# A change to a kernel

A Trainium2 kernel in raw Bass for eight cores. Each change is traced through the code before it is run; then its result is given, and at the end why.

## The inputs

From the reference program:

~~~python
D_MODEL = 2048
BATCH = 4
SEQ = 2048
DEPTH = 1
N_HEADS = 16
HEAD_DIM = 128
N_KV_GROUPS = 4
HEADS_PER_GROUP = N_HEADS // N_KV_GROUPS
ATTN_WIDTH = N_HEADS * HEAD_DIM
KV_WIDTH = N_KV_GROUPS * HEAD_DIM
CMP_BLOCK = 32
CMP_STRIDE = 16
CMP_HIDDEN = 256
SEL_BLOCK = 64
SEL_TOP_N = 8
SEL_QUERY_CHUNK = 64
WINDOW = 512
WIN_QBLOCK = 128
SCALE = HEAD_DIM ** -0.5
CONV_WIDTH = D_MODEL
CONV_K = 3
N_BRANCHES = 2
RMS_EPS = 1e-6
NEG_INF = -1e30
FORCED_SCORE = 1e4
IN_SPLIT_SIZES = (ATTN_WIDTH,
                  KV_WIDTH, KV_WIDTH,
                  KV_WIDTH, KV_WIDTH,
                  KV_WIDTH, KV_WIDTH,
                  3 * N_HEADS,
                  ATTN_WIDTH,
                  CONV_WIDTH, CONV_WIDTH, CONV_WIDTH,
                  CONV_WIDTH,
                  N_BRANCHES * D_MODEL)
N_IN = sum(IN_SPLIT_SIZES)
def setup_inputs(seed: int = 0) -> dict:
    key = jax.random.key(seed)
    ks = jax.random.split(key, 17)
    f32 = jnp.float32
    L = DEPTH
    nrm = lambda k, shape, fan: jax.random.normal(k, shape, f32) * (fan ** -0.5)
    return {
        "x": jax.random.normal(ks[0], (BATCH, SEQ, D_MODEL), f32),
        "norm_g": 1.0 + 0.02 * jax.random.normal(ks[1], (L, D_MODEL), f32),
        "w_in": nrm(ks[2], (L, D_MODEL, N_IN), D_MODEL),
        "b_in": 0.02 * jax.random.normal(ks[3], (L, N_IN), f32),
        "cmp_pe_k": 0.1 * jax.random.normal(ks[4], (L, CMP_BLOCK, HEAD_DIM), f32),
        "cmp_w1_k": nrm(ks[5], (L, CMP_BLOCK * HEAD_DIM, CMP_HIDDEN), CMP_BLOCK * HEAD_DIM),
        "cmp_w2_k": nrm(ks[6], (L, CMP_HIDDEN, HEAD_DIM), CMP_HIDDEN),
        "cmp_pe_v": 0.1 * jax.random.normal(ks[7], (L, CMP_BLOCK, HEAD_DIM), f32),
        "cmp_w1_v": nrm(ks[8], (L, CMP_BLOCK * HEAD_DIM, CMP_HIDDEN), CMP_BLOCK * HEAD_DIM),
        "cmp_w2_v": nrm(ks[9], (L, CMP_HIDDEN, HEAD_DIM), CMP_HIDDEN),
        "conv_w": nrm(ks[10], (L, CONV_K, CONV_WIDTH), CONV_K),
        "conv_b": 0.02 * jax.random.normal(ks[11], (L, CONV_WIDTH), f32),
        "p_attn": nrm(ks[12], (L, ATTN_WIDTH, D_MODEL), ATTN_WIDTH),
        "p_conv": nrm(ks[13], (L, CONV_WIDTH, D_MODEL), CONV_WIDTH),
        "w_o": nrm(ks[14], (L, D_MODEL, D_MODEL), D_MODEL),
        "final_g": 1.0 + 0.02 * jax.random.normal(ks[15], (D_MODEL,), f32),
    }
~~~

## The kernel

This version passes the check below. Parts that the changes do not touch are left out, as marked.

~~~python
import contextlib
import itertools
from collections import namedtuple
import numpy as np
import concourse.bass as bass
import concourse.mybir as mybir
from concourse.bass_utils import run_bass_kernel_spmd
F32 = mybir.dt.float32
BF16 = mybir.dt.bfloat16
AF = mybir.ActivationFunctionType
ALU = mybir.AluOpType
AX = mybir.AxisListType
D = 2048
S = 2048
OWN = 1024
N_IN = 19504
SCALE = 128 ** -0.5
NEG = -30000.0
EPS = 1e-6
OFF = dict(q=0, kc=2048, vc=2560, ks=3072, vs=3584, kw=4096, vw=4608, gn=5120, za=5168,
           u=7216, cc=9264, cb=11312, zc=13360, gm0=15408, gm1=17456)
FMSEG = [("q", 16), ("kc", 4), ("vc", 4), ("ks", 4), ("kw", 4), ("za", 16), ("u", 16), ("cc", 16),
         ("cb", 16), ("zc", 16), ("gm0", 16), ("gm1", 16)]
FMB = {}
_t = 0
for _n, _c in FMSEG:
    FMB[_n] = _t
    _t += _c
NFM = _t
CA_NG = NFM
CA_CW = CA_NG + 16
CA_CB = CA_CW + 48
CA_KV = CA_CB + 16
CA_CV = CA_KV + 16
CA_HV = CA_CV + 1
CA_PEK = CA_HV + 1
CA_PEV = CA_PEK + 32
CA_BGN = CA_PEV + 32
CA_N = CA_BGN + 48
PASS = 2.0 ** 127
LAST_SUMS = (3, 0, 1024), (6, 1024, 1792), (7, 1792, 2048)
PANEL_EX, PANEL_POST, PANEL_LAST = 2, 4, 6
FILL_BANKS = (2, 7)
CONV_EARLY = 2
X_BEHIND = {4: 0, 8: 3}
FIRST_PANELS = 4
Panel = namedtuple("Panel", "src slot after")
Chunk = namedtuple("Chunk", "seg panel col bank tile ci t0 n eng")
def plan_panels(w_in, p_attn, p_conv, w_o, w1k, w1v):
    all_ch = [(0, 512), (0, 512), (4, 512), (4, 512)]
    own_ch = [(0, 512), (512, 512)]
    conv_ch = [(0, 390), (3, 390), (6, 260)]
    panels, chunks, fills = [], [], []
    x_banks, gate_banks, own_banks = (itertools.cycle(b) for b in ((0, 1, 2, 3), (4, 5, 6), (1, 2, 3, 4, 5, 6, 0, 7)))
    value_banks, late_banks = itertools.cycle((3, 4, 5, 6)), itertools.cycle((7, 5, 6, 0, 1, 2, 3, 4))
    fill_bank = itertools.cycle(FILL_BANKS)
    def chunk(k, seg, rows, eng, bank):
        for tile, ci, t0, n in rows:
            col = {"ks": 0, "kw": 128}.get(seg, tile % 2 * 128 if n in (390, 260, 512) else 0)
            chunks.append(Chunk(seg, k, col, next(bank), tile, ci, t0, n, eng))
    def panel(src, slot, after=None):
        panels.append(Panel(src, slot, after))
        return len(panels) - 1
    def win(seg, pi, ncols=256, width=256):
        return w_in[:, OFF[seg] + pi * width:OFF[seg] + pi * width + ncols]
    def tiles(pi, chs):
        return [(pi * 2 + ct, ci, t0, n) for ct in range(2) for ci, (t0, n) in enumerate(chs)]
    for ci in (0, 2):
        for pi in range(4):
            seg = ("kc", "vc")[pi // 2]
            k = panel([win(seg, pi % 2)], (0, 1, PANEL_EX, PANEL_EX + 1)[pi]) if ci == 0 else pi
            for cj in (ci, ci + 1):
                for ct in range(2):
                    chunk(k, seg, [(pi % 2 * 2 + ct, cj) + all_ch[cj]], "act", x_banks)
    for half in range(4):
        seg, src = (("w1k", w1k), ("w1v", w1v))[half // 2]
        k = panel([src[half % 2 * 2048:(half % 2 + 1) * 2048, :]], (0, 1, PANEL_EX, PANEL_EX + 1)[half])
        chunk(k, seg, [(half % 2, 0, 0, 0)], None, itertools.repeat(None))
    def group(g, bank, value_bank):
        for pi in (2 * g, 2 * g + 1):
            chunk(panel([win("q", pi)], pi % 2), "q", tiles(pi, own_ch), "act", bank)
        k = panel([win("ks", g, 128, 128), win("kw", g, 128, 128)], 0)
        for seg in ("ks", "kw"):
            chunk(k, seg, [(g, ci, t0, n) for ci, (t0, n) in enumerate(all_ch)], "act", bank)
        k = panel([win("vs", g, 128, 128), win("vw", g, 128, 128)], 1)
        chunk(k, "vv", [(tt, g, 0, 256) for tt in range(16)], "dve", value_bank)
    chunk(panel([win("gn", 0, 48)], 1), "gn", [(2 * qt + 1, 0, 0, 48) for qt in range(8)], "dve", gate_banks)
    group(0, own_banks, value_banks)
    for g in (1, 2, 3):
        lo = len(chunks)
        group(g, fill_bank, fill_bank)
        fills.append(range(lo, len(chunks)))
    lo = len(chunks)
    for pi in range(CONV_EARLY):
        for j, seg in enumerate(("u", "cc", "cb")):
            chunk(panel([win(seg, pi)], (pi + j) % 2), seg, tiles(pi, own_ch if seg == "cb" else conv_ch),
                  "act" if seg == "u" else "dve", fill_bank)
    fills.append(range(lo, len(chunks)))
    turn = itertools.cycle([0, PANEL_POST, 1, PANEL_POST + 1])
    for pi in range(8):
        chunk(panel([win("za", pi)], next(turn), ("u", 0, 2) if pi == 1 else ("za", 0, 0)), "za", tiles(pi, own_ch), "act", late_banks)
    for pi in range(CONV_EARLY):
        chunk(panel([win("zc", pi)], next(turn)), "zc", tiles(pi, own_ch), "act", late_banks)
    for pi in range(CONV_EARLY, 8):
        chunk(panel([win("u", pi)], next(turn)), "u", tiles(pi, conv_ch), "act", late_banks)
        chunk(panel([win("cc", pi)], next(turn)), "cc", tiles(pi, conv_ch), "dve", late_banks)
        chunk(panel([win("cb", pi)], next(turn)), "cb", tiles(pi, own_ch), "dve", late_banks)
        chunk(panel([win("zc", pi)], next(turn)), "zc", tiles(pi, own_ch), "act", late_banks)
    for pi in range(8):
        cs = slice(pi * 256, pi * 256 + 256)
        chunk(panel([win("gm0", pi)], next(turn)), "gm0", tiles(pi, own_ch), "act", late_banks)
        chunk(panel([win("gm1", pi)], next(turn)), "gm1", tiles(pi, own_ch), "act", late_banks)
        chunk(panel([p_conv[:, cs]], next(turn)), "pc", tiles(pi, own_ch), "dve", late_banks)
        chunk(panel([p_attn[:, cs]], next(turn)), "pa", tiles(pi, own_ch), "dve", late_banks)
    cols = [w_o[:, pi * 256:(pi + 1) * 256] for pi in range(8)]
    for pi in range(4):
        chunk(panel([cols[pi]], next(turn)), "wo", [(qt, pi, qt * 128, 256) for qt in range(8)], "dve", late_banks)
    in_place = [panel([cols[4 + j]], PANEL_LAST + j, ("pa", 15, 1)) for j in range(3)] + [panel([cols[7]], next(turn))]
    for qt in range(8):
        for j, k in enumerate(in_place):
            chunk(k, "wo", [(qt, 4 + j, qt * 128, 256)], "dve", late_banks)
    index = {(c.seg, c.tile, c.ci): i for i, c in enumerate(chunks)}
    first, last, loads, after = [], [], [], []
    for k, p in enumerate(panels):
        used = [i for i, c in enumerate(chunks) if c.panel == k]
        first.append(used[0])
        last.append(used[-1])
        before = [j for j in range(k) if panels[j].slot == p.slot]
        loads.append(sum((2 if j >= FIRST_PANELS else 1) * len(panels[j].src) for j in before + [k]))
        after.append(last[before[-1]] if before else index.get(p.after))
    return panels, chunks, index, first, loads, after, fills
def fill_plan(chunks, fill, weights):
    plan = [[] for _ in weights]
    upto = list(itertools.accumulate(weights))
    unit = upto[-1] / sum(chunks[i].n for i in fill)
    at, s = 0, 0
    for i in fill:
        lo = 0
        for kc in range(16):
            while s + 1 < len(plan) and (at + chunks[i].n * (kc + 0.5) / 16) * unit > upto[s]:
                if kc > lo:
                    plan[s].append((i, lo, kc))
                    lo = kc
                s += 1
        plan[s].append((i, lo, 16))
        at += chunks[i].n
    return plan
def build_program():
    nc = bass.Bass("TRN2", target_bir_lowering=False)
    dt_in = lambda n, s: nc.dram_tensor(n, s, F32, kind="ExternalInput").ap()
# ... lines 151 to 163 left out
    seld = nc.dram_tensor("sel", [2, 2, 16 * 128], BF16, kind="Internal").ap()
    outd = nc.dram_tensor("out", [OWN, D], F32, kind="ExternalOutput").ap()
    panels, chunks, index, first, loads, after, fills = plan_panels(w_in, p_attn, p_conv, w_o, w1k, w1v)
    of_seg = lambda *segs: [i for i, c in enumerate(chunks) if c.seg in segs]
    mm_at = [i + 1 for i in range(len(chunks))]
    ea_at = list(itertools.accumulate(c.eng == "act" for c in chunks))
    ed_at = list(itertools.accumulate(c.eng == "dve" for c in chunks))
    with contextlib.ExitStack() as st:
        T = lambda name, shape, dt: st.enter_context(nc.sbuf_tensor("sb_" + name, shape, dt))
        sem = lambda name: st.enter_context(nc.semaphore(name))
        hT = T("hT", [128, 33024], BF16)
        R3 = T("R3", [128, 16384], BF16)
        KV = T("KV", [128, 32896], BF16)
# ... lines 177 to 199 left out
        psb = [st.enter_context(nc.psum_tensor("psum%d" % i, [128, 512], F32)) for i in range(8)]
# ... lines 201 to 237 left out
        assert PANEL_EX == 2
        d_pan = [sem("d_pan%d" % i) for i in range(len(pan))]
        d_half = [sem("d_half%d" % k) for k in range(FIRST_PANELS)]
        d_fg, d_out = sem("d_fg"), sem("d_out")
        d_res = [sem("d_res%d" % q) for q in range(8)]
        s_sq, s_rms, s_rstd, s_xn, s_tr, s_hn, s_init, s_halo, s_id = (
            sem("s_" + n) for n in ("sq", "rms", "rstd", "xn", "tr", "hn", "init", "halo", "id"))
        s_mm, s_ea, s_ed = sem("s_mm"), sem("s_ea"), sem("s_ed")
        s_warm = sem("s_warm")
        s_hb, s_hid, s_w2, s_cb = sem("s_hb"), sem("s_hid"), sem("s_w2"), sem("s_cb")
        s_gs = sem("s_gs")
        s_sc, s_sa, s_cut, s_pv, s_cch = (sem("s_" + n) for n in ("sc", "sa", "cut", "pv", "cch"))
        s_fs, s_fw = sem("s_fs"), sem("s_fw")
        s_msk, d_sel, d_turn = sem("s_msk"), sem("d_sel"), sem("d_turn")
        d_keep = [sem("d_keep%d" % i) for i in range(2)]
        s_za, s_cv, s_my = sem("s_za"), sem("s_cv"), sem("s_my")
        s_fsq, s_frs, s_fsc = sem("s_fsq"), sem("s_frs"), sem("s_fsc")
        s_lg, s_ls = sem("s_lg"), sem("s_ls")
        order = [8 * a + 2 * c + b for a in range(2) for b in range(2) for c in range(4)]
        def bias_col(seg, t):
            return cA[:, FMB[seg] + t:FMB[seg] + t + 1]
        def quad(a, ci):
            return a.rearrange("p (s two t) -> p s two t", two=2, t=128)[:, ci // 2 * 4:ci // 2 * 4 + 4, ci % 2, :]
        def smv(par, br, k):
            return sm[:, par, br, 4 * k:4 * k + 4]
        def unit_items(u):
            ql = 2 * (u % 8) + 1
            near = [0, 1] if ql == 1 else [0, 3, 1, 2] if ql == 3 else [ql - 4, ql - 3, ql, ql - 2, ql - 1]
            return [(2, kt) for kt in near] + [(1, ql)] + [(1, kt) for kt in range(ql)]
        n_items = [len(unit_items(u)) for u in range(32)]
        item0 = [0] + list(itertools.accumulate(n_items))
        items = [(u, j) for u in range(32) for j in range(n_items[u])]
        win_n = [sum(br == 2 for br, kt in unit_items(u)) for u in range(32)]
        win_end = [item0[u] + win_n[u] for u in range(32)]
        group0 = [item0[8 * g] for g in range(5)]
        weight = [2.0, 2.0, 1.5, 1.0, 1.0, 1.0, 1.0, 1.0]
        plans = [fill_plan(chunks, fills[g], [weight[u % 8] for u, j in items[group0[g]:group0[g + 1] - 6]])
                 for g in range(4)]
        def selects(u):
            return u < 32 and u % 8 >= 2
        def edge(it):
            u, j = items[it]
            ql = 2 * (u % 8) + 1
            br, kt = unit_items(u)[j]
            return "lo" if kt == ql else "hi" if br == 2 and kt == ql - 4 else None
        def masked(it):
            u, j = items[it]
            br, kt = unit_items(u)[j]
            return br == 1 and selects(u) and kt != 2 * (u % 8) + 1
        chosen = [u for u in range(32) if selects(u)]
        msk_at = list(itertools.accumulate(masked(it) for it in range(len(items))))
        def cmp_at(u, j):
            return u < 31 and j == ((0 if n_items[u] == 8 else 1) if selects(u + 1) else n_items[u] - 4)
        def cmp_values_at(u, j):
            return u < 31 and j == ((2 if n_items[u] == 8 else 3) if selects(u + 1) else n_items[u] - 2)
        def filling(u, j):
            plan = plans[u // 8]
            s = item0[u] + j - group0[u // 8]
            return plan[s] if s < len(plan) else []
        def filled(u, j):
            return [i for i, lo, hi in filling(u, j) if hi == 16]
        conv_from = [it for it, (u, j) in enumerate(items) for i in filled(u, j) if chunks[i].seg == "cc" and chunks[i].ci == 2]
        assert all(b - a > 5 for a, b in zip(conv_from, conv_from[1:]))
        ring = [("cs", 0), ("c0", 0), ("c1", 0), ("item", 0), ("item", 1)]
        for it, (u, j) in enumerate(items):
            ring += [("item", it + 2)] * (it + 2 < len(items))
            ring += [("cs", u + 1)] * cmp_at(u, j)
            ring += [("c0", u + 1)] * cmp_values_at(u, j)
# ... lines 306 to 308 left out
        cuts = [("cs", 0)] + [("item", it) for it in range(2) if edge(it)]
        for it, (u, j) in enumerate(items):
            cuts += [("item", it + 2)] * (it + 2 < len(items) and edge(it + 2) is not None)
            cuts += [("cs", u + 1)] * cmp_at(u, j)
        cut_at = {key: n + 1 for n, key in enumerate(cuts)}
        chain0 = [0] + list(itertools.accumulate(11 if selects(u) else 4 for u in range(32)))
        FN = 8
        cv_at, cv_n = {}, 0
        for c in chunks:
            steps = [(c.tile, k) for k in range(6)] if c.seg == "cc" and c.ci == 2 else []
            steps += [("z", c.tile, c.ci)] * (c.seg == "zc")
            for key in steps:
                cv_n += 1
                cv_at[key] = cv_n
        def pe_program(pe):
            def mm(out, lhsT, rhs, start, stop):
                return pe.matmul(out, lhsT=lhsT, rhs=rhs, start=start, stop=stop, skip_group_check=True)
            def transposes(tt):
                pe.wait_ge(s_xn, tt + 1)
                for half in range(2):
                    j = 2 * tt + half
                    if j >= 4:
                        pe.wait_ge(s_hn, j - 3)
                    pv = psb[4 + j % 4][:].bitcast(BF16)
                    for k8 in range(8):
                        kc = half * 8 + k8
                        t = pe.transpose(out=pv[:, k8 * 128:(k8 + 1) * 128], in_=xn[tt % 2][:, kc * 128:(kc + 1) * 128],
                                         identity=ident[:])
                    t.then_inc(s_tr, 1)
            def bank_free(i):
                used = [j for j in range(i) if chunks[j].bank == chunks[i].bank and chunks[j].eng]
                if used and chunks[used[-1]].eng == "act":
                    pe.wait_ge(s_ea, ea_at[used[-1]])
                elif used:
                    pe.wait_ge(s_ed, ed_at[used[-1]])
            def panel_ready(i):
                k = chunks[i].panel
                if first[k] == i:
                    if k < FIRST_PANELS:
                        pe.wait_ge(d_half[k], 16)
                    pe.wait_ge(d_pan[panels[k].slot], 16 * loads[k])
            def all_cols(c, kc):
                return (hown if c.ci % 2 else hctx)[:, kc, c.t0:c.t0 + 4, 2 * (c.ci % 2):2 * (c.ci % 2) + 128]
            def own_cols(c, kc):
                return hown[:, kc, 4 * c.ci:4 * c.ci + 4, 2:130]
            def halo_cols(c, kc):
                return hown[:, kc, c.t0:c.t0 + c.n // 130, :]
            def position(tt, kc):
                return hown[:, kc, tt // 2, 2:130] if tt % 2 else hctx[:, kc, tt // 2, :]
            def feature_chunk(i, cols, lo=0, hi=16):
                c = chunks[i]
                w = pan[panels[c.panel].slot]
                if lo == 0:
                    panel_ready(i)
                    bank_free(i)
                for kc in range(lo, hi):
                    rhs = cols(c, kc)
                    out = psb[c.bank][:, 0:c.n]
                    if c.seg not in ("pa", "pc"):
                        out = out.rearrange("p (s w) -> p s w", s=rhs.shape[1])
                    t = mm(out, w[:, kc, c.col:c.col + 128], rhs, kc == 0, kc == 15)
                if hi == 16:
                    t.then_inc(s_mm, 1)
            def token_chunk(i, rows, lo=0, hi=16):
                c = chunks[i]
                w = pan[panels[c.panel].slot]
                if lo == 0:
                    panel_ready(i)
                    bank_free(i)
                for kc in range(lo, hi):
                    t = mm(psb[c.bank][:, 0:c.n], rows(c.tile, kc), w[:, kc, 0:c.n], kc == 0, kc == 15)
                if hi == 16:
                    t.then_inc(s_mm, 1)
            def compress(seg, src, bank, pe_off):
                lo = index[seg, 0, 0]
                pe.wait_ge(s_ea, ea_at[index["kc" if seg == "w1k" else "vc", 3, 3]])
                for half in range(2):
                    panel_ready(lo + half)
                    w = pan[panels[chunks[lo + half].panel].slot]
                    for il in range(16):
                        i = half * 16 + il
                        for hc in range(2):
                            mm(psb[bank + 2][:, hc:hc + 1], w[:, il, hc * 128:(hc + 1) * 128],
                               peT[:, pe_off + i:pe_off + i + 1], i == 0 and hc == 0, i == 31)
                            t = mm(psb[bank + hc][:, 0:508].rearrange("p (g n) -> p g n", g=4),
                                   w[:, il, hc * 128:(hc + 1) * 128],
                                   src[:, i % 16, :, i // 16:i // 16 + 127], i == 0, i == 31)
                    t.then_inc(s_mm, 1)
            def compressed_keys():
                for hc in range(2):
                    pe.wait_ge(s_hid, hc + 1)
                    t = mm(psb[0][:, 0:508].rearrange("p (g n) -> p g n", g=4), w2[:, hc, :], hid[:, :, hc, :],
                           hc == 0, hc == 1)
                t.then_inc(s_w2, 1)
            def compressed_values():
                for hc in range(2):
                    pe.wait_ge(s_hid, 2 + hc + 1)
                    for g in range(4):
                        t = mm(psb[7][0:127, g * 128:(g + 1) * 128], hid[:, g, hc, :], w2[:, 2 + hc, :],
                               hc == 0 and g == 0, hc == 1)
                t.then_inc(s_w2, 1)
            pe.wait_ge(s_id, 2)
            for tt in range(4):
                transposes(tt)
            later = {1: (4, 5, 6, 7), 9: (8,), 10: (9,), 11: (10,), 12: (11,), 13: (12,), 14: (13,), 15: (14,), 17: (15,)}
            for n, i in enumerate(of_seg("kc", "vc")):
                pe.wait_ge(s_hn, 8 * chunks[i].ci + 8)
                feature_chunk(i, all_cols)
                for tt in later.get(n, ()):
                    transposes(tt)
            pe.wait_ge(d_pe, 16)
            pe.wait_ge(d_w2, 16)
            pe.wait_ge(s_hn, 32)
            compress("w1k", kcR, 4, 0)
            compress("w1v", vcR, 1, 32)
            compressed_keys()
            for i in of_seg("gn"):
                token_chunk(i, position)
            compressed_values()
            for n, i in enumerate([i for i in of_seg("q", "ks", "kw") if i < fills[0][0]]):
                if n == 6:
                    pe.wait_ge(s_cb, 2)
                feature_chunk(i, own_cols if chunks[i].seg == "q" else all_cols)
            def fill(u, j):
                for i, lo, hi in filling(u, j):
                    seg = chunks[i].seg
                    if seg == "vv":
                        token_chunk(i, position, lo, hi)
                    else:
                        feature_chunk(i, {"q": own_cols, "cb": own_cols, "u": halo_cols, "cc": halo_cols}.get(seg, all_cols),
                                      lo, hi)
            def ring_bank(key):
                n = ring_no[key]
                if n >= 2:
                    pe.wait_ge(s_sa, n - 1)
                return psb[n % 2]
            def cmp_scores(u):
                g, qt = divmod(u, 8)
                if qt == 0 and g:
                    pe.wait_ge(s_ea, ea_at[fills[g - 1][-1]])
                    pe.wait_ge(s_ed, ed_at[fills[g - 1][-1]])
                ps = ring_bank(("cs", u))[0:127, 0:512].rearrange("p (h q) -> p h q", h=4)
                mm(ps, kcbT[:, g, :], qT[:, 4 * g:4 * g + 4, qt * 128:(qt + 1) * 128], True, True).then_inc(s_sc, 1)
            def cmp_values(u, k, heads):
                pe.wait_ge(s_cut, cut_at["cs", u])
                ps = ring_bank((k, u))
                for n, h in enumerate(heads):
                    t = mm(ps[:, n * 161:(n + 1) * 161], ex[0:127, u % 2, h * 128:(h + 1) * 128], vcb[0:127, u // 8, :],
                           True, True)
                t.then_inc(s_sc, 1)
            def score(it):
                u, j = items[it]
                g, qt = divmod(u, 8)
                br, kt = unit_items(u)[j]
                ps = ring_bank(("item", it))[:, 0:512].rearrange("p (h q) -> p h q", h=4)
                rq = qT[:, 4 * g:4 * g + 4, qt * 128:(qt + 1) * 128]
                mm(ps, (kTb if br == 1 else kwT)[:, g, kt * 128:(kt + 1) * 128], rq, True, True).then_inc(s_sc, 1)
            def values(it):
                u, j = items[it]
                br, kt = unit_items(u)[j]
                if edge(it):
                    pe.wait_ge(s_cut, cut_at["item", it])
                elif masked(it):
                    pe.wait_ge(s_msk, msk_at[it])
                else:
                    pe.wait_ge(s_sa, sa_at["item", it])
                a = j == 0 if br == 2 else it == win_end[u]
                z = it == win_end[u] - 1 if br == 2 else j == n_items[u] - 1
                if a and u:
                    pe.wait_ge(s_fs if br == 1 else s_fw, FN * u)
                for h in range(4):
                    b = (3 if br == 1 else 5) + h // 2
                    t = mm(psb[b][:, (h % 2) * 129:(h % 2) * 129 + 129], pT[it % 3][:, h * 128:(h + 1) * 128],
                           vals[:, u // 8, br - 1, kt, :], a and h % 2 == 0, z)
                t.then_inc(s_pv, 1)
            for tt in range(16):
                if tt == 2:
                    pe.wait_ge(s_ea, ea_at[index["kw", 0, 3]])
                    cmp_scores(0)
                if tt == 8:
                    cmp_values(0, "c0", (0, 1, 2))
                    cmp_values(0, "c1", (3,))
                if tt >= 14:
                    score(tt - 14)
                token_chunk(index["vv", tt, 0], position)
            pe.wait_ge(s_halo, 1)
            pe.wait_ge(s_ed, ed_at[index["vv", 15, 0]])
            for it, (u, j) in enumerate(items):
                if it + 2 < len(items):
                    score(it + 2)
                if cmp_at(u, j):
                    cmp_scores(u + 1)
                if cmp_values_at(u, j):
                    cmp_values(u + 1, "c0", (0, 1, 2))
                fill(u, j)
                if cmp_values_at(u, j):
                    cmp_values(u + 1, "c1", (3,))
                values(it)
            for n, i in enumerate(of_seg("za")):
                if n == 1:
                    pe.wait_ge(s_fw, FN * 32)
                if n == 3:
                    pe.wait_ge(s_sa, len(ring))
                if n == 6:
                    pe.wait_ge(s_fs, FN * 32)
                feature_chunk(i, own_cols)
            for i in [i for i in of_seg("u", "cc", "cb", "zc") if i > fills[3][-1]]:
                feature_chunk(i, halo_cols if chunks[i].seg in ("u", "cc") else own_cols)
            for i in of_seg("gm0", "gm1", "pc", "pa"):
                if i == index["pc", 0, 0]:
                    pe.wait_ge(s_cv, cv_n)
                if i == index["pa", 0, 0]:
                    pe.wait_ge(s_za, 32)
                mixed = dict(pa=oT, pc=ycT).get(chunks[i].seg)
                feature_chunk(i, own_cols if mixed is None else lambda c, kc: mixed[:, kc, c.t0:c.t0 + 512])
            for i in of_seg("wo"):
                rows = lambda qt, kc: yT[:, kc, qt * 128:(qt + 1) * 128]
                if i == index["wo", 0, 0]:
                    pe.wait_ge(s_my, 28)
                    token_chunk(i, rows, 0, 14)
                    pe.wait_ge(s_my, 32)
                    token_chunk(i, rows, 14, 16)
                else:
                    token_chunk(i, rows)
        def act_program(act):
            def stat_ops(tt):
                act.wait_ge(d_x[tt % 4], 16 * (tt // 4 + 1))
                if tt:
                    act.wait_ge(s_sq, tt)
                act.activation(out=sq, in_=xb[tt % 4], func=AF.Square, accum_out=stat[:, tt:tt + 1]).then_inc(s_sq, 1)
                act.wait_ge(s_sq, tt + 1)
                act.activation(out=stat[:, 16 + tt:17 + tt], in_=stat[:, tt:tt + 1], func=AF.Sqrt, scale=1.0 / D,
                               bias=EPS).then_inc(s_rms, 1)
# ... lines 542 to 545 left out
            def evac(i, out, func, bias):
                c = chunks[i]
                act.wait_ge(s_mm, mm_at[i])
                return act.activation(out=out, in_=psb[c.bank][:, 0:c.n], func=func, bias=bias)
            def keys(i):
                c = chunks[i]
                act.wait_ge(s_mm, mm_at[i])
                act.activation(out=quad((kTb if c.seg == "ks" else kwT)[:, c.tile, :], c.ci),
                               in_=psb[c.bank][:, 0:512].rearrange("p (s t) -> p s t", s=4), func=AF.Identity,
                               bias=bias_col(c.seg, c.tile)).then_inc(s_ea, 1)
            def queries(i):
                c = chunks[i]
                evac(i, qT[:, c.tile, c.t0:c.t0 + 512], AF.Identity, bias_col("q", c.tile)).then_inc(s_ea, 1)
            def conv_u(i):
                c = chunks[i]
                if c.tile >= 2:
                    act.wait_ge(s_cv, cv_at[c.tile - 2, 5])
                evac(i, ub[c.tile % 2][:, c.t0 * 130:c.t0 * 130 + c.n], AF.Identity, bias_col("u", c.tile)).then_inc(s_ea, 1)
            def by_phase(i):
                c = chunks[i]
                dst = kcR if c.seg == "kc" else vcR
                by_n = dst[:, :, c.tile, :].rearrange("p r (s two n) -> p r s two n", two=2, n=8)
                act.wait_ge(s_mm, mm_at[i])
                act.activation(out=by_n[:, :, c.t0:c.t0 + 4, c.ci % 2, :],
                               in_=psb[c.bank][:, 0:512].rearrange("p (s n r) -> p r s n", s=4, r=16), func=AF.Identity,
                               bias=bias_col(c.seg, c.tile)).then_inc(s_ea, 1)
            def hidden(seg, n):
                bank = (4, 1)[n]
                act.wait_ge(s_hb, n + 1)
                act.wait_ge(s_mm, mm_at[index[seg, 1, 0]])
                if n:
                    act.wait_ge(s_w2, 1)
                for hc in range(2):
                    act.activation(out=hid[:, :, hc, :], in_=psb[bank + hc][:, 0:508].rearrange("p (g n) -> p g n", g=4),
                                   func=AF.Silu, bias=hb[:, hc:hc + 1]).then_inc(s_hid, 1)
# ... lines 581 to 586 left out
            hidden("w1v", 1)
            act.wait_ge(s_ed, ed_at[index["gn", 15, 0]])
            act.activation(out=gsig[:], in_=gsig[:], func=AF.Sigmoid).then_inc(s_gs, 1)
            for i in of_seg("q", "ks", "kw"):
                if i < fills[0][0]:
                    (queries if chunks[i].seg == "q" else keys)(i)
            def cmp_copy(u, k, h0, hn):
                n = ring_no[k, u]
                if u:
                    act.wait_ge(s_cch, chain0[u])
                if u >= 2:
                    act.wait_ge(s_fs, FN * (u - 1))
                act.wait_ge(s_sc, n + 1)
                act.activation(out=oc[:, u % 2, h0:h0 + hn, :],
                               in_=psb[n % 2][:, 0:161 * hn].rearrange("p (h c) -> p h c", h=hn),
                               func=AF.Identity).then_inc(s_sa, 1)
            def cmp_exp(u):
                n = ring_no["cs", u]
                act.wait_ge(s_sc, n + 1)
                act.activation(out=ex[0:127, u % 2, :], in_=psb[n % 2][0:127, 0:512], func=AF.Exp,
                               bias=cA[0:127, CA_CV:CA_CV + 1], scale=SCALE).then_inc(s_sa, 1)
            def item_exp(it):
                n = ring_no["item", it]
                u, j = items[it]
                act.wait_ge(s_sc, n + 1)
                if it >= 3:
                    act.wait_ge(s_pv, it - 2)
                if unit_items(u)[j][1] == 0:
                    act.activation(out=pT[it % 3][:], in_=psb[n % 2][:, 0:512], func=AF.Exp,
                                   bias=cA[:, CA_KV:CA_KV + 1], scale=SCALE).then_inc(s_sa, 1)
                else:
                    act.activation(out=pT[it % 3][:], in_=psb[n % 2][:, 0:512], func=AF.Exp, scale=SCALE).then_inc(s_sa, 1)
            cmp_exp(0)
            cmp_copy(0, "c0", 0, 3)
            cmp_copy(0, "c1", 3, 1)
            item_exp(0)
            item_exp(1)
            for it, (u, j) in enumerate(items):
                if it + 2 < len(items):
                    item_exp(it + 2)
                if cmp_at(u, j):
                    cmp_exp(u + 1)
                if cmp_values_at(u, j):
                    cmp_copy(u + 1, "c0", 0, 3)
                for i in filled(u, j):
                    if chunks[i].seg == "q":
                        queries(i)
                    elif chunks[i].seg in ("ks", "kw"):
                        keys(i)
                    elif chunks[i].seg == "u":
                        conv_u(i)
                if cmp_values_at(u, j):
                    cmp_copy(u + 1, "c1", 3, 1)
            for n, i in enumerate(of_seg("za")):
                if n >= 2:
                    act.wait_ge(s_za, n - 1)
                evac(i, pT[n % 2][:], AF.Silu, bias_col("za", chunks[i].tile)).then_inc(s_ea, 1)
            for i in of_seg("u", "zc"):
                c = chunks[i]
                if c.seg == "u":
                    if i > fills[3][-1]:
                        conv_u(i)
                else:
                    if c.tile:
                        act.wait_ge(s_cv, cv_at["z", c.tile - 1, c.ci])
                    evac(i, zs[c.ci], AF.Silu, bias_col("zc", c.tile)).then_inc(s_ea, 1)
            act.wait_ge(s_cv, cv_n)
            for i in of_seg("gm0", "gm1"):
                c = chunks[i]
                if c.tile >= 2:
                    act.wait_ge(s_my, 2 * (c.tile - 2) + c.ci + 1)
                evac(i, (g0 if c.seg == "gm0" else g1)[:, c.tile % 2, c.ci, :], AF.Sigmoid,
                     bias_col(c.seg, c.tile)).then_inc(s_ea, 1)
            for qt in range(7):
                for half in range(2):
                    f = 4 * qt + 2 * half
                    act.wait_ge(s_ed, ed_at[index["wo", qt, 4 * half + 3]])
                    if f:
                        act.wait_ge(s_fsq, f)
                    act.activation(out=wk[:, 0:1024], in_=resid[:, qt, half * 1024:half * 1024 + 1024], func=AF.Square,
                                   accum_out=stat[:, 48 + half:49 + half]).then_inc(s_fsq, 1)
                    act.wait_ge(s_fsq, f + 1)
# ... lines 669 to 674 left out
            for n, (ci, lo, hi) in enumerate(LAST_SUMS):
                f = 28 + 2 * n
                act.wait_ge(s_ed, ed_at[index["wo", 7, ci]])
                act.wait_ge(s_fsq, f)
                act.activation(out=wk[:, 0:hi - lo], in_=resid[:, 7, lo:hi], func=AF.Square,
                               accum_out=stat[:, 48 + n:49 + n]).then_inc(s_fsq, 1)
                act.wait_ge(s_fsq, f + 1)
                last = n == len(LAST_SUMS) - 1
                act.activation(out=stat[:, 63:64] if last else stat[:, 51 + n:52 + n], in_=stat[:, 48 + n:49 + n],
                               func=AF.Sqrt if last else AF.Identity, scale=1.0 / D,
# ... lines 685 to 689 left out
        def dve_program(dve):
            def normed(tt):
                dve.wait_ge(s_rms, tt + 1)
                dve.reciprocal(out=stat[:, 32 + tt:33 + tt], in_=stat[:, 16 + tt:17 + tt]).then_inc(s_rstd, 1)
                if tt >= 2:
                    dve.wait_ge(s_tr, 2 * (tt - 1))
                dve.wait_ge(s_rstd, tt + 1)
                dve.tensor_scalar(out=xn[tt % 2], in0=xb[tt % 4], scalar1=stat[:, 32 + tt:33 + tt], scalar2=None,
                                  op0=ALU.mult).then_inc(s_xn, 1)
            def gained(tt):
                for half in range(2):
                    j = 2 * tt + half
                    dve.wait_ge(s_tr, j + 1)
                    pos = order[tt]
                    to = hown[:, :, pos // 2, 2:130] if pos % 2 else hctx[:, :, pos // 2, :]
                    dve.tensor_tensor(
                        out=to[:, half * 8:half * 8 + 8, :],
                        in0=psb[4 + j % 4][:].bitcast(BF16).rearrange("p (k t) -> p k t", k=8),
                        in1=cA[:, CA_NG + half * 8:CA_NG + half * 8 + 8].unsqueeze(2).to_broadcast([128, 8, 128]),
                        op=ALU.mult).then_inc(s_hn, 1)
# ... lines 710 to 712 left out
            for tt in range(16):
                gated = tt + 1 in X_BEHIND
                if tt + 1 < 16 and not gated:
                    normed(tt + 1)
                gained(tt)
# ... lines 718 to 721 left out
            def compressed(seg, n):
                dve.wait_ge(s_mm, mm_at[index[seg, 1, 0]])
                if n:
                    dve.wait_ge(s_hid, 2)
                dve.tensor_copy(out=hb[:], in_=psb[(6, 3)[n]][:, 0:2]).then_inc(s_hb, 1)
            def compressed_out(seg, n):
                dve.wait_ge(s_w2, n + 1)
                if seg == "w1k":
                    dve.tensor_copy(out=kcbT[:], in_=psb[0][:, 0:508].rearrange("p (g n) -> p g n", g=4)).then_inc(s_cb, 1)
                else:
                    dve.tensor_copy(out=vcb[0:127, :, 0:128],
                                    in_=psb[7][0:127, 0:512].rearrange("p (g d) -> p g d", g=4)).then_inc(s_cb, 1)
# ... lines 734 to 742 left out
            def both_values(i):
                c = chunks[i]
                dve.wait_ge(s_mm, mm_at[i])
                dve.tensor_tensor(out=vals[:, c.ci, :, c.tile, 0:128],
                                  in0=psb[c.bank][:, 0:256].rearrange("p (w d) -> p w d", w=2), in1=bvv[:, c.ci, :, :],
                                  op=ALU.add).then_inc(s_ed, 1)
            for n, i in enumerate(of_seg("gn")):
                dve.wait_ge(s_mm, mm_at[i])
                dve.tensor_tensor(out=gsig[:, n, :], in0=psb[chunks[i].bank][:, 0:48], in1=cA[:, CA_BGN:CA_BGN + 48],
                                  op=ALU.add).then_inc(s_ed, 1)
            compressed_out("w1v", 1)
            for tt in range(8):
                both_values(index["vv", tt, 0])
            dve.wait_ge(s_init, 5)
            dve.wait_ge(s_ed, ed_at[index["gn", 15, 0]])
            dve.wait_ge(d_cC, 16)
            dve.wait_ge(s_gs, 1)
# ... lines 760 to 800 left out
            def chain(u):
                for k in range(5) if selects(u) else (0, 4):
                    chain_step(u, k)
            def finish_step(u, br, k):
# ... lines 805 to 808 left out
                if k == 0:
                    dve.wait_ge(s_pv, item0[u + 1] if br == 1 else win_end[u])
                    if u >= 2:
                        dve.wait_ge(f, FN * (u - 1))
# ... lines 813 to 836 left out
            def finish(u, br):
                for k in range(3):
                    finish_step(u, br, k)
            def mask(it):
                u, j = items[it]
                kt = unit_items(u)[j][1]
                p = pT[it % 3][:].rearrange("p (h q) -> p h q", h=4)
                if j == win_n[u] + 1:
                    dve.wait_ge(d_keep[u % 2], 32 * sum(v % 2 == u % 2 for v in chosen[:chosen.index(u) + 1]))
                dve.wait_ge(s_sa, sa_at["item", it])
                dve.tensor_tensor(out=p, in0=p, in1=keep[:, u % 2, kt, :].unsqueeze(1).to_broadcast([128, 4, 128]),
                                  op=ALU.min).then_inc(s_msk, 1)
            def conv(i):
                c = chunks[i]
                ut, yt = ub[c.tile % 2], yb[c.tile % 4]
                if c.seg == "cc":
                    sl = ut[:, c.t0 * 130:c.t0 * 130 + c.n]
                    dve.wait_ge(s_ea, ea_at[index["u", c.tile, c.ci]])
                    dve.wait_ge(s_mm, mm_at[i])
                    dve.scalar_tensor_tensor(out=sl, in0=psb[c.bank][:, 0:c.n], scalar=bias_col("cc", c.tile), in1=sl,
                                             op0=ALU.add, op1=ALU.mult).then_inc(s_ed, 1)
                elif c.seg == "cb":
                    sl = yt[:, c.t0:c.t0 + 512]
                    dve.wait_ge(s_cv, cv_at[c.tile, 5])
                    dve.wait_ge(s_mm, mm_at[i])
                    dve.scalar_tensor_tensor(out=sl, in0=psb[c.bank][:, 0:c.n], scalar=bias_col("cb", c.tile), in1=sl,
                                             op0=ALU.add, op1=ALU.mult).then_inc(s_ed, 1)
                else:
                    dve.wait_ge(s_ed, ed_at[index["cb", c.tile, c.ci]])
                    dve.wait_ge(s_ea, ea_at[i])
                    dve.tensor_tensor(out=ycT[:, c.tile, c.t0:c.t0 + 512], in0=yt[:, c.t0:c.t0 + 512], in1=zs[c.ci],
                                      op=ALU.mult).then_inc(s_cv, 1)
            for tt in range(8, 16):
                both_values(index["vv", tt, 0])
            def conv_step(tile, k):
                ut, yt = ub[tile % 2], yb[tile % 4]
# ... lines 873 to 875 left out
                if k == 0:
                    dve.wait_ge(s_ed, ed_at[index["cc", tile, 2]])
                    dve.tensor_scalar(out=ut[:, 0:2], in0=ut[:, 0:2], scalar1=cA[:, CA_HV:CA_HV + 1], scalar2=None,
                                      op0=ALU.mult).then_inc(s_cv, 1)
# ... lines 880 to 891 left out
            chain(0)
            for it, (u, j) in enumerate(items):
                for tile in range(2 * CONV_EARLY):
                    if 1 <= it - conv_from[tile] <= 5:
                        conv_step(tile, it - conv_from[tile])
                for k in range(5):
                    if selects(u) and selects(u + 1) and cmp_values_at(u, j - 1 - k):
                        chain_step(u + 1, k)
                for k in range(3):
                    if selects(u) and j == n_items[u] - 3 + k:
                        finish_step(u, 2, k)
                if it + 2 < len(items) and masked(it + 2):
                    mask(it + 2)
                for i in filled(u, j):
                    if chunks[i].seg == "vv":
                        both_values(i)
                    elif chunks[i].seg in ("cc", "cb"):
                        conv(i)
                        if chunks[i].seg == "cc" and chunks[i].ci == 2:
                            conv_step(chunks[i].tile, 0)
                if cmp_values_at(u, j) and not (selects(u) and selects(u + 1)):
                    chain(u + 1)
                if not selects(u) and it == win_end[u] - 1:
                    finish(u, 2)
                if j == n_items[u] - 1:
                    finish(u, 1)
            for n, i in enumerate(of_seg("za")):
                c = chunks[i]
                sl = oT[:, c.tile, c.t0:c.t0 + 512]
                if n == 0:
                    dve.wait_ge(d_turn, 16 * 32)
                dve.wait_ge(s_ea, ea_at[i])
                dve.tensor_tensor(out=sl, in0=sl, in1=pT[n % 2][:], op=ALU.mult).then_inc(s_za, 1)
            for i in of_seg("cc", "cb", "zc"):
# ... lines 926 to 930 left out
            for i in of_seg("pc", "pa"):
                c = chunks[i]
                gate, gb = ("gm0", g0) if c.seg == "pa" else ("gm1", g1)
                sl = gb[:, c.tile % 2, c.ci, :]
                dve.wait_ge(s_ea, ea_at[index[gate, c.tile, c.ci]])
                dve.wait_ge(s_mm, mm_at[i])
                dve.tensor_tensor(out=sl, in0=psb[c.bank][:, 0:c.n], in1=sl, op=ALU.mult).then_inc(s_ed, 1)
                if c.seg == "pa":
                    dve.wait_ge(s_ed, ed_at[i])
                    dve.tensor_tensor(out=yT[:, c.tile, c.t0:c.t0 + 512], in0=g1[:, c.tile % 2, c.ci, :], in1=sl,
                                      op=ALU.add).then_inc(s_my, 1)
            def scaled(qt):
                dve.wait_ge(s_fsq, 4 * qt + 4)
                dve.reciprocal(out=stat[:, 40 + qt:41 + qt], in_=stat[:, 56 + qt:57 + qt]).then_inc(s_frs, 1)
                dve.wait_ge(s_frs, qt + 1)
                for half in range(2):
                    sl = resid[:, qt, half * 1024:half * 1024 + 1024]
                    dve.scalar_tensor_tensor(out=sl, in0=sl, scalar=stat[:, 40 + qt:41 + qt],
                                             in1=fgb[:, half * 1024:half * 1024 + 1024], op0=ALU.mult,
                                             op1=ALU.mult).then_inc(s_fsc, 1)
            for i in of_seg("wo"):
# ... lines 952 to 955 left out
                dve.wait_ge(s_mm, mm_at[i])
                dve.tensor_tensor(out=sl, in0=psb[c.bank][:, 0:256], in1=sl, op=ALU.add).then_inc(s_ed, 1)
                if c.ci == 4 and c.tile:
                    if c.tile == 1:
                        dve.wait_ge(d_fg, 16)
                    scaled(c.tile - 1)
                if c.tile == 7 and c.ci >= 6:
                    for n, (ci, lo, hi) in enumerate(LAST_SUMS):
                        if ci == 3 and c.ci == 6 or ci == c.ci:
                            dve.wait_ge(s_ed, ed_at[index["wo", 7, ci]])
                            if ci < 7:
                                dve.wait_ge(s_fsq, 29 + 2 * n)
# ... lines 968 to 1007 left out
            def cut(it):
                lo = edge(it) == "lo"
                p = pT[it % 3][:].rearrange("p (h q) -> p h q", h=4)
                pool.wait_ge(s_sa, sa_at["item", it])
                pool.affine_select(out=p, in_=p, pattern=[[0, 4], [1 if lo else -1, 128]], compare_op=ALU.is_ge,
                                   fill=0.0, base=0 if lo else -1, channel_multiplier=-1 if lo else 1).then_inc(s_cut, 1)
            def cmp_cut(u):
                p = ex[0:127, u % 2, :].rearrange("p (h q) -> p h q", h=4)
                qt = u % 8
                pool.wait_ge(s_sa, sa_at["cs", u])
                pool.affine_select(out=p, in_=p, pattern=[[0, 4], [1, 128]], compare_op=ALU.is_ge, fill=0.0,
                                   base=128 * (2 * qt + 1) - 31, channel_multiplier=-16).then_inc(s_cut, 1)
# ... lines 1020 to 1043 left out
        def sp_program(sp):
# ... lines 1045 to 1053 left out
            def turned(u):
                g, qt = divmod(u, 8)
                sp.wait_ge(s_fs, FN * (u + 1))
                sp.dma_start_transpose(out=oT[:, 4 * g:4 * g + 4, qt * 128:(qt + 1) * 128], in_=obf[:]).then_inc(d_turn, 16)
            def kept(u):
# ... lines 1059 to 1068 left out
                for two in range(2):
                    sp.dma_start(out=keep[64 * two:64 * two + 64, par, 0:tiles, :].rearrange("p k q -> p (k q)"),
                                 in_=seld[par, two:two + 1, 0:tiles * 128].to_broadcast([64, tiles * 128])).then_inc(d_keep[par], 16)
            for u in range(32):
                if u:
# ... lines 1074 to 1104 left out
def own_rows(h):
    return np.arange(S).reshape(16, 128)[h::2].reshape(-1)
# ... lines 1107 to 1129 left out
_NC_CACHE = {}
# ... lines 1131 to 1140 left out
    for seg, cnt in FMSEG:
# ... lines 1142 to 1169 left out
        m.update(xctx=np.ascontiguousarray(xc), cA=np.ascontiguousarray(cA), cB=cB, cC=cC)
# ... lines 1171 to 1180 left out
~~~

## The check

Each version is built for the chip and then run in the instruction-level simulator with its race detector on. The run must end, and the outputs must be finite and agree with the reference within bounds. A version can fail by a data race, a semaphore race, a deadlock, NaN or inf, wrong values, a read of memory that it has not written, or a refusal by the build. The simulator fills memory that was never written with NaN and refuses most reads of bytes that still belong to an earlier tile.

## Change 1, to the kernel above

~~~diff
--- before.py
+++ after.py
@@ -52,7 +52,7 @@
     conv_ch = [(0, 390), (3, 390), (6, 260)]
     panels, chunks, fills = [], [], []
     x_banks, gate_banks, own_banks = (itertools.cycle(b) for b in ((0, 1, 2, 3), (4, 5, 6), (1, 2, 3, 4, 5, 6, 0, 7)))
-    value_banks, late_banks = itertools.cycle((3, 4, 5, 6)), itertools.cycle((7, 5, 6, 0, 1, 2, 3, 4))
+    value_banks, late_banks = itertools.cycle((3, 4, 5, 6)), itertools.cycle((5, 6, 0, 1, 3, 4, 7, 2))
     fill_bank = itertools.cycle(FILL_BANKS)
     def chunk(k, seg, rows, eng, bank):
         for tile, ci, t0, n in rows:
@@ -95,10 +95,13 @@
         for j, seg in enumerate(("u", "cc", "cb")):
             chunk(panel([win(seg, pi)], (pi + j) % 2), seg, tiles(pi, own_ch if seg == "cb" else conv_ch),
                   "act" if seg == "u" else "dve", fill_bank)
-    fills.append(range(lo, len(chunks)))
     turn = itertools.cycle([0, PANEL_POST, 1, PANEL_POST + 1])
     for pi in range(8):
-        chunk(panel([win("za", pi)], next(turn), ("u", 0, 2) if pi == 1 else ("za", 0, 0)), "za", tiles(pi, own_ch), "act", late_banks)
+        k = panel([win("za", pi)], next(turn), ("u", 0, 2) if pi == 1 else ("za", 1, 0))
+        chunk(k, "za", tiles(pi, own_ch)[:2], "act", late_banks if pi else fill_bank)
+        if pi == 0:
+            fills.append(range(lo, len(chunks)))
+        chunk(k, "za", tiles(pi, own_ch)[2:], "act", late_banks)
     for pi in range(CONV_EARLY):
         chunk(panel([win("zc", pi)], next(turn)), "zc", tiles(pi, own_ch), "act", late_banks)
     for pi in range(CONV_EARLY, 8):
@@ -271,7 +274,7 @@
         win_end = [item0[u] + win_n[u] for u in range(32)]
         group0 = [item0[8 * g] for g in range(5)]
         weight = [2.0, 2.0, 1.5, 1.0, 1.0, 1.0, 1.0, 1.0]
-        plans = [fill_plan(chunks, fills[g], [weight[u % 8] for u, j in items[group0[g]:group0[g + 1] - 6]])
+        plans = [fill_plan(chunks, fills[g], [weight[u % 8] for u, j in items[group0[g]:group0[g + 1]]])
                  for g in range(4)]
         def selects(u):
             return u < 32 and u % 8 >= 2
@@ -435,7 +438,7 @@
                     if seg == "vv":
                         token_chunk(i, position, lo, hi)
                     else:
-                        feature_chunk(i, {"q": own_cols, "cb": own_cols, "u": halo_cols, "cc": halo_cols}.get(seg, all_cols),
+                        feature_chunk(i, {"q": own_cols, "cb": own_cols, "za": own_cols, "u": halo_cols, "cc": halo_cols}.get(seg, all_cols),
                                       lo, hi)
             def ring_bank(key):
                 n = ring_no[key]
@@ -445,8 +448,7 @@
             def cmp_scores(u):
                 g, qt = divmod(u, 8)
                 if qt == 0 and g:
-                    pe.wait_ge(s_ea, ea_at[fills[g - 1][-1]])
-                    pe.wait_ge(s_ed, ed_at[fills[g - 1][-1]])
+                    pe.wait_ge(s_ea, ea_at[index["kw", g, 3]])
                 ps = ring_bank(("cs", u))[0:127, 0:512].rearrange("p (h q) -> p h q", h=4)
                 mm(ps, kcbT[:, g, :], qT[:, 4 * g:4 * g + 4, qt * 128:(qt + 1) * 128], True, True).then_inc(s_sc, 1)
             def cmp_values(u, k, heads):
@@ -472,6 +474,8 @@
                     pe.wait_ge(s_msk, msk_at[it])
                 else:
                     pe.wait_ge(s_sa, sa_at["item", it])
+                if j == 0 and u >= 8:
+                    pe.wait_ge(s_ed, ed_at[index["vv", 2 * (u % 8) + 1, u // 8]])
                 a = j == 0 if br == 2 else it == win_end[u]
                 z = it == win_end[u] - 1 if br == 2 else j == n_items[u] - 1
                 if a and u:
@@ -505,9 +509,11 @@
                     cmp_values(u + 1, "c1", (3,))
                 values(it)
             for n, i in enumerate(of_seg("za")):
-                if n == 1:
+                if n < 2:
+                    continue
+                if n == 2:
                     pe.wait_ge(s_fw, FN * 32)
-                if n == 3:
+                if n == 4:
                     pe.wait_ge(s_sa, len(ring))
                 if n == 6:
                     pe.wait_ge(s_fs, FN * 32)
~~~

### Trace

1. The diff in order.
   - `late_banks` is reordered to 5, 6, 0, 1, 3, 4, 7, 2.
   - `fills[3]` now closes after za tile 0, so za(0,0) and za(0,1) take fill banks 2 and 7. The `after` key for za panels becomes ("za",1,0).
   - The plan weights lose the `- 6`, so fills run to the last item of each group.
   - PE `fill` maps "za" to `own_cols`.
   - `cmp_scores` waits only for `ea_at[index["kw", g, 3]]`, and its `s_ed` wait goes.
   - `values` gains an `s_ed` wait on vv at j == 0 for u >= 8.
   - PE's za loop skips n = 0, 1. Its `s_fw` and `s_sa` waits move to n = 2 and n = 4.
   - The ACT, DVE and SP programs are not edited.

2. Late banks. After the skip, n = 2, 3 use banks 5, 6 behind `s_fw`, FN*32. n = 4, 5 use 0, 1 behind `s_sa`, len(ring). n = 6, 7 use 3, 4 behind `s_fs`. n = 8 uses 7 and n = 9 uses 2, where `bank_free` waits for the ACT evacuations of za(0,1) and za(0,0). Each attention bank has its wait before reuse.

3. Fill banks. A group gives 8 + 4 + 4 + 16 = 32 chunks and conv gives 2*(6 + 6 + 4) = 32, so the cycle stays even. cb(3,0) sits in bank 2 and cb(3,1) in 7, followed by za(0,0) in 2 and za(0,1) in 7. `bank_free` waits for `ed_at` of those two cb chunks, which DVE evacuates in its `filled` loop. That closes the PSUM side.

4. The plan for g = 3. Unit item counts are 4, 8, 11, 13, 15, 17, 19, 21, total 108, so the items are 324 to 431. The weights sum to 8 + 16 + 16.5 + 85 = 125.5. The columns are 2*(2080 + 2080 + 2048) + 1024 = 13440, giving a unit of about 0.009338.
   - cc tile 0 ends at 3111.9 * unit = 29.06, slot 15. cc tile 1 ends at 38.77, slot 21. The gap of 6 satisfies `b - a > 5`. Tiles 2 and 3 lie near 87.0 and 96.7, about ten slots apart.
   - cb(0,0) ends near 43.6, well past slot 20 where conv step 5 of tile 0 runs, so DVE does not wait on itself.
   - za(0,0) ends at (12416 + 496) * unit = 120.57. Slot 22 reaches 40.5 and each later slot adds 1, so it lands in slot 103, item 427. za(0,1) ends near 125.35, slot 107, item 431.

5. Could the thinner `cmp_scores` wait expose q or k? In a group fill, q, ks and kw come before vv, and ACT evacuates in that order. Thus `ea_at` of kw(g,3) covers q and both key tensors. At u = 7 `cmp_scores(8)` runs at j = n - 4, and the first `score` of unit 8 is issued at j = n - 2, after it.

6. Could `values` read `vals` before vv arrives? Unit u uses kt up to ql = 2*(u % 8) + 1. The new wait names `index["vv", 2 * (u % 8) + 1, u // 8]`, and DVE increments `s_ed` in tt order. At u = 8 that covers tt = 1, at u = 15 tt = 15. The last vv fill is issued before the last `values` of the preceding group, and DVE's `both_values` comes before its `finish(u, 1)`, so neither side waits on the other.

7. Panels. za panel 0 has slot 0 and follows the conv panel cc1 there. za panel 3 is the first user of slot 5 and now waits on za(1,0), the first za chunk after the item loop. How the loads are interleaved is in left-out lines, so when panel za 0 is issued is not judged.

8. ACT evacuation of the moved chunks. In the item loop ACT handles "q", "ks"/"kw" and "u", and passes over "za". After the loop, `evac(i, pT[n % 2][:], AF.Silu, ...)` runs for n = 0 and 1. Its only wait for those two is `act.wait_ge(s_mm, mm_at[i])`, since `s_za` applies from n >= 2. The destinations are pT[0] and pT[1], which are also the attention probability buffers `pT[it % 3]`. In the old code za(0,0) came after every `values` on PE, so its `s_mm` implied that all pT reads were over. The Trainium skill's TensorE page says matmuls start and complete in program order, which made that implication sound.

9. Does `s_mm` still imply it? Last users: 429 % 3 = 0, 430 % 3 = 1, 431 % 3 = 2.
   - za(0,1) writes pT[1]. Its last matmul is in the fill of item 431, after `values(430)` in PE order, so `s_mm` covers the reader.
   - za(0,0) writes pT[0]. Its increment comes in the fill of item 427, before `values(427)`, `values(428)` and `values(429)`. The reader of pT[0] that matters is `values(429)`.

10. Does another ACT wait cover `values(429)`? The last ACT item is `item_exp(431)`, with `act.wait_ge(s_pv, it - 2)`, i.e. s_pv >= 429. `s_pv` reaches 429 after `values(428)`; `values(429)` makes it 430. Its `s_sc` wait is for `score(431)`, which PE issues at the start of iteration 429, ahead of that iteration's fill and `values(429)`. `score(431)` waits through `ring_bank` for exp(429), which again precedes the read. After exp(431) ACT has no remaining wait on PV progress, so nothing orders the Silu write of pT[0] after the PE read.

11. The DVE side is open as well. Item 429 belongs to u = 31, j = 18, br = 1, kt = 12, so it is masked. `mask(429)` reads and writes pT[0] and signals `s_msk`; ACT never waits on `s_msk`. After `score(431)` PE still issues part of the za(0,1) fill and then waits for the mask, so the ACT write can land before or during `values(429)`.

12. Weighing. Banks, fill order, vv waits and plan assertions hold on the printed lines. The fault is pT[0]: ACT overwrites it with za(0,0) under an `s_mm` value reached two iterations before its last attention use. The missing ordering is structural and exists on every schedule, so a race report is expected before wrong values are compared. The left-out load order is the remaining uncertainty.

Verdict before the run: it fails with a data race (chance of passing: 5 in 100).

### Result

The version failed with a data race.

~~~text
RaceCondition: Single-core race (core 0)
WRITE(sb_pT0) without proper synchronization with prior op READ(sb_pT0) which is PE instruction #6056, but this WRITE is only synchronized with PE instructions through #6052.
Prior Instruction I-7530 :  PE Matmult out=[dt.float32@psum3_set:[[512, 128], [1, 129]]] in=[dt.bfloat16@sb_KV_set+30316:[[32896, 128], [1, 129]], dt.bfloat16@sb_pT0_set:[[512, 128], [1, 128]]] start_tensor_calc=False stop_tensor_calc=False tile_size=(128, 128) tile_position=(0, 0) 
Current Instruction I-15506 : ACT Activation out=[dt.bfloat16@sb_pT0_set:[[512, 128], [1, 512]]] in=[dt.float32@psum2_set:[[512, 128], [1, 512]], dt.float32@sb_cA_set+32:[[354, 128], [1, 1]], 1, 0] func=ActivationFunctionType.Silu  update:S[s_ea]++1
~~~

## Trying a fix

Steps 8 to 11 found this fault. The read, #6056, fits head 0 of `values(429)` into bank 3; #6052 fits `score(431)`, with three za(0,1) matmuls between. The Silu from psum2 is za(0,0). ACT must wait on `s_pv` before it, which covers the mask too.

~~~diff
--- before.py
+++ after.py
@@ -645,4 +645,6 @@
                     cmp_copy(u + 1, "c1", 3, 1)
             for n, i in enumerate(of_seg("za")):
+                if n == 0:
+                    act.wait_ge(s_pv, len(items))
                 if n >= 2:
                     act.wait_ge(s_za, n - 1)
~~~

`s_pv` gains one count per `values`, so `len(items)` places both Silu writes after every attention read of pT[0] and pT[1]. `values(429)` itself waits for its mask. No cycle forms: ACT has already issued exp(431), and PE reaches `values(431)` without needing a za evacuation. The failed run shows that bank 2 was filled and read, so panel 0 arrived. Left-out panel order and reuse of memory later in the kernel remain the risk. Chance of passing: 85 in 100.

The patched version passed the check.

The run confirms that the `s_pv` wait closes the reported race and that no other failure shows; the patched version was not run on a chip. It cures the fault and keeps the whole change. `s_pv` 430 would cover both buffers, since `s_mm` of za(0,1) already follows `values(430)`. Waiting for all 432 is thus stricter than the buffers need.

## Why change 1 failed

An overwrite of a `pT` buffer must be ordered after the buffer's last reader. In `item_exp`, `act.wait_ge(s_pv, it - 2)` gives that order.

In the original kernel every za matmul followed every `values` in PE order. Matmuls complete in program order, so `s_mm` alone implied that the reads were over.

A chip could be harmed: the Trainium skill's architecture page says that engines run independently unless a semaphore orders them, so the probabilities in `pT[0]` may be overwritten before `values(429)` reads them (not run).

The trace in hindsight. Steps 9 and 10 decided it, by finding `values(429)` beyond both `s_mm` of za(0,0) and `s_pv` 429. Their item numbers hold when recounted, as do the 108 items and 13440 columns of step 4.

Step 11's second hazard, `mask(429)` on DVE against the same write, is not in the message. The patched version closes it too, since `values(429)` waits for `s_msk` before it raises `s_pv`.

Step 7 left the panel load order open because the lines that load the panels are left out. The patched version keeps those panels, banks, plans and vv waits, and it passed the check with them.

To carry over. When a matmul chunk is moved earlier among other PE work, check what its completion semaphore used to imply about the buffer its evacuation overwrites. Find that buffer's last reader in the new order and the wait that covers it.
